# A change to a kernel

A Trainium2 kernel in Tile for eight cores. Each change is traced through the code before it is run; then its result is given, and at the end why.

## The inputs

From the reference program:

~~~python
D_MODEL = 1024
BATCH = 1
SEQ = 1024
DEPTH = 1
CHUNK = 64
CONV_WIDTH = 512
CONV_GROUPS = 8
CONV_TAPS = 3
N_HEADS = 8
HEAD_DIM = 64
ATTN_WIDTH = N_HEADS * HEAD_DIM
D_FF = 4 * D_MODEL
Q_BLOCK = 128
N_MOD = 6
EPS = 1e-6
IN_COLS = 3 * CONV_WIDTH + 3 * ATTN_WIDTH + 2 * D_MODEL
kernel_name = "hybrid_shortconv_stickbreaking_block"
_drawn_inputs = setup_float32
def setup_float32(seed: int = 0) -> dict:
    key = jax.random.key(0)
    ks = jax.random.split(key, 16)
    f32 = jnp.float32
    L, D = DEPTH, D_MODEL
    def nrm(k, shape, fan_in):
        return jax.random.normal(k, shape, f32) * (fan_in ** -0.5)
    def gain(k):
        return 1.0 + 0.05 * jax.random.normal(k, (L, D), f32)
    return {
        "x": jax.random.normal(ks[0], (BATCH, SEQ, D), f32),
        "c": jax.random.normal(ks[1], (BATCH, D), f32),
        "w_ada": nrm(ks[2], (L, D, N_MOD * D), D) * 0.5,
        "b_ada": 0.01 * jax.random.normal(ks[3], (L, N_MOD * D), f32),
        "g_pre_mix": gain(ks[4]),
        "g_post_mix": gain(ks[5]),
        "g_pre_mlp": gain(ks[6]),
        "g_post_mlp": gain(ks[7]),
        "w_in": nrm(ks[8], (L, D, IN_COLS), D),
        "conv_w": nrm(ks[9], (L, CONV_TAPS, CONV_WIDTH), CONV_TAPS),
        "w_proj_conv": nrm(ks[10], (L, CONV_WIDTH, D), CONV_WIDTH),
        "w_proj_attn": nrm(ks[11], (L, ATTN_WIDTH, D), ATTN_WIDTH),
        "w_out": nrm(ks[12], (L, D, D), D),
        "w_mlp_in": nrm(ks[13], (L, D, D_FF), D),
        "w_mlp_out": nrm(ks[14], (L, D_FF, D), D_FF),
    }
def setup_float32(seed=0):
    import zlib
    import numpy as np
    out = dict(_drawn_inputs(seed))
    spreads = {}
    factors = {'b_ada': 3.55, 'g_post_mlp': 2.777}
    for name, (base, spread) in spreads.items():
        noise = np.random.default_rng([zlib.crc32(name.encode()), seed]).standard_normal(out[name].shape)
        drawn = base * np.exp(spread * noise) if base else spread * noise
        out[name] = __import__('jax').numpy.asarray(drawn.astype(out[name].dtype))
    for name, factor in factors.items():
        out[name] = (out[name] * factor).astype(out[name].dtype)
    return out
def setup_inputs():
    return {k: jnp.asarray(v).astype(jnp.bfloat16) for k, v in setup_float32(0).items()}
~~~

## The kernel

This version passes the check below.

~~~python
from contextlib import ExitStack
from concourse import mybir, bass
import concourse.tile as tile
from concourse.libnrt import PhysicalAddress, get_dma_mask_from_physical, logical_to_physical_core_id
ACT = mybir.ActivationFunctionType
ALU = mybir.AluOpType
AX = mybir.AxisListType
BF = mybir.dt.bfloat16
F32 = mybir.dt.float32
ET = mybir.EngineType
G8 = [list(range(8))]
SH = ("core_a", "core_b", "hbm")
EPS = 1e-6
NEG = 30000.0
def input_shard_spec():
    return {
        "x": (None, SH, None),
        "w_ada": (None, SH, None),
        "c": (None, SH),
        "conv_w": (None, None, SH),
        "w_mlp_in": (None, None, "hbm"),
        "w_mlp_out": (None, "hbm", None),
    }
def kernel(tc, ins, outs):
    nc = tc.nc
    x_in = ins["x"][0]
    out = outs[0][0]
    es = ExitStack()
    with es:
        sb = es.enter_context(tc.sbuf_pool(name="sb", bufs=1))
        ps = es.enter_context(tc.psum_pool(name="ps", bufs=1))
        es1 = ExitStack()
        s1 = es1.enter_context(tc.sbuf_pool(name="s1", bufs=1))
        es.enter_context(tc.manual_schedule(engines={ET.PE, ET.Activation, ET.DVE, ET.Pool, ET.SP}))
        def mm_tile(name):
            return ps.tile([128, 512], F32, name=name, tag="mm", bufs=2)
        def zz_tile(name):
            return ps.tile([128, 512], F32, name=name, tag="zz", bufs=4)
        def tp_tile(name):
            return ps.tile([128, 8, 128], BF, name=name, tag="tp", bufs=1)
        def acc_tile(name):
            return ps.tile([128, 512], F32, name=name, tag="acc", bufs=1)
        def small(name, n=1, dt=F32):
            return sb.tile([128, n], dt, name=name)
        def slot(m):
            return 2 * (m % 4) + m // 4
        xr = s1.tile([128, 1024], BF, name="xr")
        nc.sync.dma_start(out=xr[:], in_=x_in)
        wada = s1.tile([128, 6144], BF, name="wada")
        wa_in = ins["w_ada"][0]
        cT = small("cT", 1, BF)
        nc.scalar.dma_start(out=cT[:], in_=ins["c"][:, :].rearrange("b p -> p b"))
        nc.scalar.dma_start(out=wada[:, 1024:2048], in_=wa_in[:, 1024:2048])
        w_in = ins["w_in"][0]
        wraw = s1.tile([128, 8, 640], BF, name="wraw")
        gates = []
        def wcol(s):
            d = nc.sync.dma_start(out=wraw[:, :, 64 * s:64 * s + 64], in_=w_in[:, bass.ds(pid * 64 + 512 * s, 64)].rearrange("(k p) n -> p k n", p=128))
            while gates:
                after(d, gates.pop(), "gate")
        pid = nc.sync.partition_id()
        wcol(3)
        wcol(2)
        epst = small("epst")
        nc.gpsimd.memset(epst[:], EPS)
        dsq = small("dsq")
        nc.scalar.activation(dsq[:], epst[:], ACT.Sqrt)
        ones = small("ones", 128, BF)
        nc.gpsimd.memset(ones[:], 1.0)
        cst = sb.tile([128, 512], BF, name="cst")
        ident = cst[:, 0:128]
        ntri = cst[:, 128:256]
        nones = cst[:, 256:384]
        maskb = cst[:, 384:512]
        nc.gpsimd.affine_select(ident, ones[:], [[-1, 128]], ALU.is_equal, 0.0, base=0, channel_multiplier=1)
        nc.gpsimd.memset(nones, -1.0)
        nc.gpsimd.affine_select(ntri, nones, [[-1, 128]], ALU.is_ge, 0.0, base=0, channel_multiplier=1)
        nc.gpsimd.memset(maskb, -NEG)
        nc.gpsimd.affine_select(maskb, maskb, [[-1, 128]], ALU.is_ge, 0.0, base=0, channel_multiplier=1)
        prm = s1.tile([128, 128], BF, name="prm")
        nc.vector.memset(prm[:], 0.0)
        prm2 = s1.tile([128, 128], BF, name="prm2")
        nc.vector.memset(prm2[:], 0.0)
        nc.sync.dma_start(out=prm[0:48, :], in_=ins["b_ada"][0].rearrange("(j p) -> j p", p=128))
        nc.sync.dma_start(out=prm[48:56, :], in_=ins["g_pre_mix"][0].rearrange("(j p) -> j p", p=128))
        wcol(4)
        nc.sync.dma_start(out=prm2[0:8, :], in_=ins["g_pre_mlp"][0].rearrange("(j p) -> j p", p=128))
        wcol(5)
        chain = []
        depth = [4]
        def hold():
            gates.append(nc.gpsimd.nop())
        def after(d, inst, why):
            tc.add_manual_dep(d.ins, inst.ins.name, mybir.DependencyInfo(mybir.DependencyClass.Sync, mybir.DependencyReason.DATA), reason=why)
        def bulk(dst, src):
            d = nc.sync.dma_start(out=dst, in_=src)
            while gates:
                after(d, gates.pop(), "gate")
            if len(chain) >= depth[0]:
                after(d, chain[-depth[0]], "throttle")
            chain.append(d)
        zcol = small("zcol", 128, BF)
        nc.vector.memset(zcol[:], 0.0)
        onesm = small("onesm", 128, BF)
        nc.gpsimd.memset(onesm[:], 1.0 / 128.0)
        eps2 = small("eps2")
        nc.gpsimd.memset(eps2[:], EPS * EPS)
        mgA = sb.tile([128, 9, 8], F32, name="mgA")
        mgS = sb.tile([128, 9, 8], F32, name="mgS")
        mgB = sb.tile([128, 8, 32], F32, name="mgB")
        HK = [(0, 1), (1, 1), (2, 1), (3, 1), (4, 2), (6, 2)]
        hTq = [s1.tile([128, 8, n, 128], BF, name="hT%d" % k0) for k0, n in HK]
        def hk(k):
            i = max(i for i, (k0, n) in enumerate(HK) if k0 <= k)
            return hTq[i], k - HK[i][0]
        tG = [sb.tile([128, 8, 2, 64], BF, name="tG%d" % w) for w in range(2)]
        Ec = sb.tile([64, 8, 128], BF, name="Ec")
        Ea = sb.tile([64, 8, 128], BF, name="Ea")
        junk = s1.tile([128, 1024], BF, name="junk")
        ssh = small("ssh", 2)
        sse = small("sse")
        rsx = small("rsx")
        nc.scalar.activation(junk[:, 0:512], xr[:, 0:512], ACT.Square, scale=1.0 / 32.0, accum_out=ssh[:, 0:1])
        nc.vector.scalar_tensor_tensor(junk[:, 512:1024], xr[:, 512:1024], 1.0 / 1024.0, xr[:, 512:1024], ALU.mult, ALU.mult, accum_out=ssh[:, 1:2])
        nc.vector.tensor_scalar(sse[:], ssh[:, 1:2], EPS, None, ALU.add)
        nc.scalar.activation(rsx[:], ssh[:, 0:1], ACT.Sqrt, bias=sse[:])
        nc.vector.reciprocal(rsx[:], rsx[:])
        mpA = mm_tile("mpA")
        msA = small("msA", 16)
        dg = small("dg", 128, BF)
        def keep_warm(n, w=512):
            warm = acc_tile("warm")
            for _ in range(n):
                if w <= 128:
                    nc.tensor.matmul(warm[:, 0:w], lhsT=zcol[:], rhs=zcol[:, 0:w], start=True, stop=True)
                else:
                    nc.tensor.matmul(warm[:, 0:w], lhsT=ident, rhs=cst[:, 0:w], start=True, stop=True)
        keep_warm(22, 128)
        xrp = ps.tile([128, 8, 128], BF, name="xrp", tag="zz", bufs=4)
        xrT = sb.tile([128, 8, 128], BF, name="xrT")
        for k in range(8):
            nc.tensor.transpose(xrp[:, slot(k), :], xr[:, k * 128:(k + 1) * 128], ident)
        for j in range(8, 16):
            nc.tensor.matmul(mpA[:, j:j + 1], lhsT=wada[:, j * 128:(j + 1) * 128], rhs=cT[:], start=True, stop=True)
        nc.vector.tensor_scalar(dg[:], ident, rsx[:], None, ALU.mult)
        nc.vector.tensor_copy(msA[:, 8:16], mpA[:, 8:16])
        keep_warm(3, 128)
        xp = [zz_tile("xp") for _ in range(2)]
        xT = s1.tile([128, 8, 128], BF, name="xT")
        for k in range(8):
            nc.tensor.matmul(xp[k // 4][:, (k % 4) * 128:(k % 4 + 1) * 128], lhsT=xr[:, k * 128:(k + 1) * 128], rhs=dg[:], start=True, stop=True)
        def xevac(k0, n, eng):
            dst = xT[:, k0:k0 + n, :].rearrange("p k t -> p (k t)")
            src = xp[k0 // 4][:, (k0 % 4) * 128:(k0 % 4 + n) * 128]
            eng(dst, src)
        xevac(0, 1, nc.vector.tensor_copy)
        xevac(1, 1, nc.scalar.copy)
        xevac(2, 2, nc.vector.tensor_copy)
        xevac(4, 4, nc.scalar.copy)
        nc.scalar.copy(xrT[:], xrp[:])
        prmT_ps = mm_tile("prmT_ps")
        nc.tensor.matmul(prmT_ps[:, 0:128], lhsT=prm[:], rhs=ident, start=True, stop=True)
        prmT = small("prmT", 128)
        nc.vector.tensor_copy(prmT[:], prmT_ps[:, 0:128])
        nc.vector.tensor_scalar(mgA[:, 8, :], prmT_ps[:, 8:16], 1.0, None, ALU.add)
        nc.vector.tensor_copy(mgS[:, 8, :], prmT_ps[:, 0:8])
        cs = ExitStack()
        cc = cs.enter_context(tc.collective(replica_groups=G8, shared_outs=[mgA[:, 0:8, :], mgS[:, 0:8, :]] + [t[:] for t in hTq] + [mgB[:], tG[0][:], tG[1][:], Ec[:], Ea[:]], sems=12))
        sA, sB, sAt, sGA, sGB, sS = cc.sems[:6]
        sC = sB
        sX = cc.sems[6:12]
        iA = cc.remote_dma_broadcast_einops(mgA[:, 0:8, :], msA[:, 8:16], remote_sem=sA, repeat="R p f -> S p R f")
        iX = []
        def xsend(i):
            k0, n = HK[i]
            iX.append(cc.remote_dma_broadcast_einops(hTq[i][:].rearrange("p r k t -> p r (k t)"), xT[:, k0:k0 + n, :].rearrange("p k t -> p (k t)"), remote_sem=sX[i], repeat="R p f -> S p R f"))
        xsend(0)
        xsend(1)
        hold()
        wsh = nc.sync.dma_start(out=wada[:, 0:1024], in_=wa_in[:, 0:1024])
        after(wsh, gates.pop(), "gate")
        for i in range(2, 5):
            xsend(i)
        cc.wait_inc(sA, iA, acquire=[mgA[:, 0:8, :]])
        keep_warm(8)
        def mod_sum(mg, lo, n, nm):
            md = small("md" + nm, n)
            nc.vector.tensor_reduce(md[:], mg[:].rearrange("p r j -> p j r"), axis=AX.X, op=ALU.add)
            nc.vector.tensor_tensor(md[:], md[:], prmT[:, lo:lo + n], ALU.add)
            return md
        md1 = small("md1", 8)
        nc.vector.tensor_reduce(md1[:], mgA[:].rearrange("p r j -> p j r"), axis=AX.X, op=ALU.add)
        gs1 = small("gs1", 8)
        nc.vector.tensor_tensor(gs1[:], md1[:], prmT[:, 48:56], ALU.mult)
        sh1 = small("sh1", 8, BF)
        mdS = small("mdS", 8)
        for i in range(3):
            cc.wait_inc(sX[i], iX[i], acquire=[hTq[i][:]])
        def shift_send():
            mpS = acc_tile("mpS")
            for j in range(8):
                nc.tensor.matmul(mpS[:, j:j + 1], lhsT=wada[:, j * 128:(j + 1) * 128], rhs=cT[:], start=True, stop=True)
            nc.vector.tensor_copy(msA[:, 0:8], mpS[:, 0:8])
            iS = cc.remote_dma_broadcast_einops(mgS[:, 0:8, :], msA[:, 0:8], remote_sem=sS, repeat="R p f -> S p R f")
            xsend(5)
            hold()
            for i in range(3, 5):
                cc.wait_inc(sX[i], iX[i], acquire=[hTq[i][:]])
            cc.wait_inc(sS, iS, acquire=[mgS[:, 0:8, :]])
            cc.wait_inc(sX[5], iX[5], acquire=[hTq[5][:]])
            nc.vector.tensor_reduce(mdS[:], mgS[:].rearrange("p r j -> p j r"), axis=AX.X, op=ALU.add)
            nc.vector.tensor_copy(sh1[:], mdS[:])
            late_loads()
        wt = s1.tile([128, 8, 640], BF, name="wt")
        def wscale(k, lo, hi, act=False, pool=False):
            if act:
                nc.scalar.activation(wt[:, k, lo:hi], wraw[:, k, lo:hi], ACT.Copy, scale=gs1[:, k:k + 1])
            elif pool:
                nc.gpsimd.tensor_scalar(wt[:, k, lo:hi], wraw[:, k, lo:hi], gs1[:, k:k + 1], None, ALU.mult)
            else:
                nc.vector.tensor_scalar(wt[:, k, lo:hi], wraw[:, k, lo:hi], gs1[:, k:k + 1], None, ALU.mult)
        wscale(0, 128, 256)
        wscale(1, 128, 256)
        wscale(0, 256, 384, act=True)
        wscale(1, 256, 384, act=True)
        for k in range(2, 8):
            wscale(k, 128, 384, act=(k % 4 == 2))
        dsp = small("dsp")
        nc.scalar.activation(dsp[:], epst[:], ACT.Softplus)
        wpc = sb.tile([128, 4, 1024], BF, name="wpc")
        wpa = sb.tile([128, 4, 1024], BF, name="wpa")
        wo = sb.tile([128, 8, 1024], BF, name="wo")
        w1 = ins["w_mlp_in"][0]
        w2 = ins["w_mlp_out"][0]
        NG = 4
        wis, wos = [], []
        loads = []
        def load_group(g, pool, bufs):
            a = pool.tile([128, 8, 512], BF, name="wi", tag="w8", bufs=bufs)
            b = pool.tile([128, 4, 1024], BF, name="wmo", tag="w8", bufs=bufs)
            wis.append(a)
            wos.append(b)
            for h in range(4):
                bulk(a[:, 2 * h:2 * h + 2, :], w1[256 * h:256 * (h + 1), g * 512:(g + 1) * 512].rearrange("(k p) n -> p k n", p=128))
                yield
            for h in range(4):
                bulk(b[:, h:h + 1, :], w2[g * 512 + 128 * h:g * 512 + 128 * (h + 1), :].rearrange("(k p) n -> p k n", p=128))
                yield
        def load(n):
            for _ in range(n):
                while loads and next(loads[0], "end") == "end":
                    loads.pop(0)
        def late_loads():
            wcol(0)
            wcol(1)
            nc.sync.dma_start(out=prm2[8:16, :], in_=ins["g_post_mix"][0].rearrange("(j p) -> j p", p=128))
            nc.sync.dma_start(out=prm2[16:24, :], in_=ins["g_post_mlp"][0].rearrange("(j p) -> j p", p=128))
            for i in range(2):
                nc.sync.dma_start(out=prm2[32:35, 64 * i:64 * i + 64], in_=ins["conv_w"][0])
            nc.sync.dma_start(out=wraw[:, :, 384:640], in_=w_in[:, bass.ds(pid * 256 + 3072, 256)].rearrange("(k p) n -> p k n", p=128))
            for q in range(4):
                bulk(wada[:, 2048 + 1024 * q:3072 + 1024 * q], wa_in[:, 2048 + 1024 * q:3072 + 1024 * q])
            for dst, nm in ((wpc, "w_proj_conv"), (wpa, "w_proj_attn")):
                for h in range(4):
                    bulk(dst[:, h:h + 1, :], ins[nm][0][128 * h:128 * (h + 1), :].rearrange("(s p) n -> p s n", p=128))
            for h, n in [(0, 1), (1, 1), (2, 1), (3, 1), (4, 1), (5, 1), (6, 2)]:
                bulk(wo[:, h:h + n, :], ins["w_out"][0][128 * h:128 * (h + n), :].rearrange("(k p) n -> p k n", p=128))
            loads.extend([load_group(0, sb, 4), load_group(1, sb, 4)])
            load(6)
        bias = small("bias", 5)
        bq = small("bq")
        bg = small("bg", 2)
        def biasmm(gs):
            pb = acc_tile("pb")
            for g in gs:
                for k in range(8):
                    nc.tensor.matmul(pb[:, g:g + 1], lhsT=wraw[:, k, g * 128:(g + 1) * 128], rhs=sh1[:, k:k + 1], start=(k == 0), stop=(k == 7))
            for lo, hi in ((0, 1), (1, 3), (3, 5)):
                if lo in gs:
                    nc.vector.tensor_copy(bias[:, lo:hi], pb[:, lo:hi])
        def hx(k, c):
            t, i = hk(k)
            return t[:, 4 * c:4 * c + 4, i, :]
        def proj(p, g, c, ks):
            for k in ks:
                nc.tensor.matmul(p[:], lhsT=wt[:, k, g * 128:(g + 1) * 128], rhs=hx(k, c), start=(k == 0), stop=(k == 7))
        qT = s1.tile([128, 1024], BF, name="qT")
        nc.gpsimd.memset(qT[64:128, :], 0.0)
        kvT = s1.tile([128, 1024], BF, name="kvT")
        vN = s1.tile([128, 8, 128], BF, name="vN")
        nc.gpsimd.memset(vN[:, :, 64:128], 0.0)
        bS = s1.tile([128, 512], BF, name="bS")
        uS = s1.tile([128, 1024], BF, name="uS")
        vc = s1.tile([128, 514], BF, name="vc")
        nc.vector.memset(vc[0:64, 0:2], 0.0)
        H = [slice(0, 512), slice(512, 1024)]
        p1 = [None, None]
        p2 = [None, None]
        for c in range(2):
            mk = zz_tile if c == 0 else mm_tile
            p1[c], p2[c] = mk("p1"), mk("p2")
        for k in range(4):
            for c in range(2):
                proj(p1[c], 1, c, [k])
            for c in range(2):
                proj(p2[c], 2, c, [k])
            if k == 2:
                shift_send()
        for k in range(8):
            wscale(k, 0, 128, pool=True)
        for k in range(8):
            wscale(k, 384, 640, pool=True)
        def u_evac(c):
            nc.vector.tensor_scalar(uS[64:128, H[c]], p1[c][0:64, :], bias[0:64, 1:2], None, ALU.add)
        def kv_evac(c):
            nc.vector.tensor_scalar(kvT[:, H[c]], p2[c][:], bias[:, 2:3], None, ALU.add)
        for c in range(2):
            proj(p1[c], 1, c, range(4, 6))
            proj(p2[c], 2, c, range(4, 6))
        biasmm([1, 2])
        nc.vector.tensor_scalar(bq[:], bias[:, 1:2], 0.125, None, ALU.mult)
        for c in range(2):
            proj(p1[c], 1, c, range(6, 8))
            nc.scalar.activation(qT[0:64, H[c]], p1[c][64:128, :], ACT.Identity, bias=bq[64:128, :], scale=0.125)
            proj(p2[c], 2, c, range(6, 8))
            kv_evac(c)
            if c == 0:
                u_evac(0)
        prmT2_ps = tp_tile("prmT2_ps")
        nc.tensor.transpose(prmT2_ps[:, 0, :], prm2[:], ident)
        prmT2 = small("prmT2", 128)
        oC = s1.tile([64, 1024], BF, name="oC")
        tg = [sb.tile([128, 8, 2, 64], BF, name="tg%d" % w) for w in range(2)]
        msB = small("msB", 32)
        incs = {}
        tanhs = []
        phase = {"exp": False}
        def vN_make(c):
            vp = tp_tile("vp")
            for t in range(4 * c, 4 * c + 4):
                nc.tensor.transpose(vp[:, t, :], kvT[:, t * 128:(t + 1) * 128], ident)
            ts = slice(4 * c, 4 * c + 4)
            nc.vector.tensor_copy(vN[:, ts, 0:64], vp[:, ts, 64:128])
        mpBt = []
        mpj = list(range(32))
        def modb_mm(n):
            if not mpBt:
                mpBt.append(ps.tile([128, 512], F32, name="mpB", tag="tp", bufs=1))
            for _ in range(n):
                j = mpj.pop(0)
                nc.tensor.matmul(mpBt[0][:, j:j + 1], lhsT=wada[:, (16 + j) * 128:(17 + j) * 128], rhs=cT[:], start=True, stop=True)
        def f_modb():
            nc.vector.tensor_copy(msB[:], mpBt[0][:, 0:32])
            incs["B"] = cc.remote_dma_broadcast_einops(mgB[:], msB[:], remote_sem=sB, repeat="R p f -> S p R f")
            cc.wait_inc(sB, incs["B"] + incs["C"], acquire=[Ec[:], mgB[:]])
        p0 = [None, None]
        def f_p0(c, n):
            def run():
                if n == 0:
                    p0[c] = mm_tile("p0")
                proj(p0[c], 0, c, range(2 * n, 2 * n + 2))
            return run
        def p0_evac(c):
            P = slice(64 * c, 64 * c + 64)
            nc.vector.scalar_tensor_tensor(vc[P, 2:514], p0[c][64:128, :], bias[64:128, 0:1], uS[64:128, H[c]], ALU.add, ALU.mult)
            nc.vector.tensor_scalar(bS[P, :], p0[c][0:64, :], bias[0:64, 0:1], None, ALU.add)
        def conv_taps():
            nc.vector.tensor_copy(vc[64:128, 0:2], vc[0:64, 512:514])
            ya = s1.tile([128, 512], BF, name="ya")
            yb = s1.tile([128, 512], BF, name="yb")
            nc.vector.tensor_scalar(ya[:], vc[:, 2:514], prmT2[:, 34:35], None, ALU.mult)
            nc.vector.scalar_tensor_tensor(yb[:], vc[:, 1:513], prmT2[:, 33:34], ya[:], ALU.mult, ALU.add)
            nc.vector.scalar_tensor_tensor(ya[:], vc[:, 0:512], prmT2[:, 32:33], yb[:], ALU.mult, ALU.add)
            for c in range(2):
                P = slice(64 * c, 64 * c + 64)
                nc.vector.tensor_tensor(oC[:, H[c]], ya[P, :], bS[P, :], ALU.mult)
            incs["C"] = cc.remote_dma_broadcast_einops(Ec[:], oC[:].rearrange("p (s f) -> p s f", s=8), remote_sem=sC, rearrange="R p S f -> S p R f")
        def f_wg():
            biasmm([0, 3, 4])
            nc.vector.tensor_scalar(bg[:], bias[:, 3:5], 0.5, None, ALU.mult)
        pgs = {}
        def f_pg(w, j, n):
            def run():
                if n == 0:
                    pgs[w, j] = mm_tile("pg")
                for k in range(2 * n, 2 * n + 2):
                    t, i = hk(k)
                    nc.tensor.matmul(pgs[w, j][:], lhsT=wt[:, k, 384 + 128 * j:512 + 128 * j], rhs=t[:, :, i, 64 * w:64 * w + 64], start=(k == 0), stop=(k == 7))
                if n == 3:
                    tanhs.append((w, j))
                    if phase["exp"]:
                        flush_tanh()
            return run
        def flush_tanh():
            while tanhs:
                w, j = tanhs.pop(0)
                nc.scalar.activation(tg[w][:, :, j, :], pgs[w, j][:].rearrange("p (s t) -> p s t", s=8), ACT.Tanh, bias=bg[:, j:j + 1], scale=0.5)
        def gates_send(w):
            return cc.remote_dma_broadcast_einops(tG[w][:].rearrange("p r j t -> p r (j t)"), tg[w][:].rearrange("p s j t -> p s (j t)"), remote_sem=(sGA, sGB)[w], rearrange="R p S f -> S p R f")
        mods = []
        gs2 = small("gs2", 8)
        vcols = []
        def modvecs():
            md2 = mod_sum(mgB, 16, 32, "b")
            nc.vector.scalar_tensor_tensor(gs2[:], md2[:, 16:24], 1.0, prmT2[:, 0:8], ALU.add, ALU.mult)
            for lo, gcol, sc in ((0, 8, 0.5), (24, 16, 1.0)):
                v = small("v%d" % gcol, 8)
                nc.vector.scalar_tensor_tensor(v[:].rearrange("p (i h) -> p h i", h=2), md2[:, lo:lo + 8].rearrange("p (h i) -> p h i", h=2), sc, prmT2[:, gcol:gcol + 8].rearrange("p (h i) -> p h i", h=2), ALU.mult, ALU.mult)
                vcols.append(v)
            mods.append(md2)
        fillers = [f_p0(c, n) for c in range(2) for n in range(4)]
        fillers += [f_pg(w, j, n) for w in range(2) for j in range(2) for n in range(4)]
        def fill(n):
            for _ in range(n):
                if fillers:
                    fillers.pop(0)()
        sp, Ss, zs, ats, po = {}, {}, {}, {}, {}
        oS = s1.tile([64, 1024], BF, name="oS")
        def qlo(i, c):
            return max(0, 128 * (i - 4 * c))
        def zt(i, c):
            p = zz_tile("pz")
            lo = qlo(i, c)
            diag = i >= 4 * c
            nc.tensor.matmul(p[:, lo:512], lhsT=kvT[:, i * 128:(i + 1) * 128], rhs=qT[:, c * 512 + lo:(c + 1) * 512], start=True, stop=not diag)
            if diag:
                nc.tensor.matmul(p[:, lo:lo + 128], lhsT=ident, rhs=maskb, start=False, stop=True)
            s = s1.tile([128, 512], BF, name="sp", tag="sp", bufs=8)
            nc.scalar.activation(s[:, lo:512], p[:, lo:512], ACT.Softplus)
            zs[i, c], sp[i, c] = p, s
            last = 4 * c + 3
            if i == last - 1:
                Ss[i, c] = sp[last, c]
            elif i < last - 1:
                S = s1.tile([128, 512], BF, name="S", tag="S", bufs=6)
                l1, l2 = qlo(i + 1, c), qlo(i + 2, c)
                if l2 > l1:
                    nc.vector.tensor_copy(S[:, l1:l2], sp[i + 1, c][:, l1:l2])
                nc.vector.tensor_tensor(S[:, l2:512], Ss[i + 1, c][:, l2:512], sp[i + 1, c][:, l2:512], ALU.add)
                Ss[i, c] = S
        def tri(i, c):
            p = zs[i, c]
            lo = qlo(i, c)
            last = 4 * c + 3
            nc.tensor.matmul(p[:, lo:512], lhsT=ntri, rhs=sp[i, c][:, lo:512], start=False, stop=(i == last), skip_group_check=True)
            if i < last:
                l1 = qlo(i + 1, c)
                nc.tensor.matmul(p[:, l1:512], lhsT=nones, rhs=Ss[i, c][:, l1:512], start=False, stop=True, skip_group_check=True)
            a = s1.tile([128, 512], BF, name="aT", tag="aT", bufs=4)
            nc.scalar.activation(a[:, lo:512], p[:, lo:512], ACT.Exp)
            ats[i, c] = a
        def av(i, c):
            lo = qlo(i, c)
            if i == 4 * c + 3:
                po[c] = acc_tile("po")
            nc.tensor.matmul(po[c][:, lo:512], lhsT=vN[:, i, :], rhs=ats[i, c][:, lo:512], start=(i == 4 * c + 3), stop=(i == 0), skip_group_check=True)
            if i == 0:
                nc.vector.tensor_copy(oS[:, H[c]], po[c][0:64, :])
        P1 = [(i, 0) for i in (3, 2, 1, 0)]
        P2 = [(i, 1) for i in (7, 6, 5, 4)]
        P3 = [(i, 1) for i in (3, 2, 1, 0)]
        def exp_on(on):
            phase["exp"] = on
            if on:
                flush_tanh()
        u_evac(1)
        for t in P1[:2]:
            zt(*t)
        f_wg()
        for t in P1[2:]:
            zt(*t)
        nc.vector.tensor_copy(prmT2[:], prmT2_ps[:, 0, :])
        fill(4)
        for t in P1:
            tri(*t)
        p0_evac(0)
        vN_make(0)
        fill(2)
        for n, (t, u) in enumerate(zip(P1, P2)):
            av(*t)
            zt(*u)
        vN_make(1)
        fill(2)
        p0_evac(1)
        for t in P2:
            tri(*t)
        conv_taps()
        fill(2)
        for n, (t, u) in enumerate(zip(P2, P3)):
            modb_mm(4)
            av(*t)
            modb_mm(4)
            zt(*u)
        f_modb()
        fill(2)
        for t in P3[:2]:
            tri(*t)
        exp_on(True)
        for t in P3[2:]:
            tri(*t)
        fill(4)
        modvecs()
        Ec2 = sb.tile([128, 4, 128], BF, name="Ec2")
        Ea2 = sb.tile([128, 4, 128], BF, name="Ea2")
        def pair_sum(e2, e):
            ev = e[:].rearrange("p (s two) f -> p s two f", two=2)
            for h in range(2):
                nc.vector.tensor_copy(e2[64 * h:64 * h + 64], ev[:, :, h, :])
        pair_sum(Ec2, Ec)
        for t in P3:
            av(*t)
        iAt = cc.remote_dma_broadcast_einops(Ea[:], oS[:].rearrange("p (s f) -> p s f", s=8), remote_sem=sAt, rearrange="R p S f -> S p R f")
        iGA = gates_send(0)
        hold()
        load(100)
        shx = sb.tile([128, 8, 64], BF, name="shx")
        gsx = sb.tile([128, 8, 64], BF, name="gsx")
        nc.gpsimd.tensor_copy(shx[:].rearrange("p (i h) t -> p i h t", h=2), mods[0][:, 8:16].rearrange("p (h i) -> p i h", h=2).unsqueeze(3).to_broadcast([128, 4, 2, 64]))
        nc.gpsimd.tensor_copy(gsx[:].rearrange("p (i h) t -> p i h t", h=2), gs2[:].rearrange("p (h i) -> p i h", h=2).unsqueeze(3).to_broadcast([128, 4, 2, 64]))
        cc.wait_inc(sGA, iGA, acquire=[tG[0][:]])
        cc.wait_inc(sAt, iAt, acquire=[Ea[:]])
        def wk(name, dt=F32, n=512):
            return sb.tile([128, n], dt, name=name, tag=name, bufs=1)
        def m3(ap):
            return ap.rearrange("p (m t) -> p m t", t=64)
        def colb(v, lo, n):
            return v[:, lo:lo + n].unsqueeze(2).to_broadcast([128, n, 64])
        def rowb(v, n):
            return v[:, 0:64].unsqueeze(1).to_broadcast([128, n, 64])
        def ymm(E, wgt, w):
            p = zz_tile("py")
            for m in range(8):
                for q in range(4):
                    nc.tensor.matmul(p[:, m * 64:(m + 1) * 64], lhsT=wgt[:, q, m * 128:(m + 1) * 128], rhs=E[:, q, 64 * w:64 * w + 64], start=(q == 0), stop=(q == 3))
            return p
        def gate(w, i):
            return tG[w][:, 4 * i:4 * i + 4, :, :].rearrange("p r j t -> p (r j) t")
        m1, mT, pm, sqA, sqX, um, st, x1T, gx, h2T, sd, es_, e4, Ds = ({} for _ in range(14))
        HH = [slice(0, 256), slice(256, 512)]
        def merge_c(w, p):
            m1[w] = wk("m1", BF)
            nc.vector.scalar_tensor_tensor(m3(m1[w][:]), gate(w, 0), 1.0, m3(p[:]), ALU.add, ALU.mult)
        def merge_a(w, p):
            m2 = wk("m2", BF)
            mT[w] = wk("mT", BF)
            for h in range(2):
                nc.vector.scalar_tensor_tensor(m3(m2[:, HH[h]]), gate(w, 1)[:, 4 * h:4 * h + 4, :], 1.0, m3(p[:, HH[h]]), ALU.add, ALU.mult)
            for h in range(2):
                nc.vector.tensor_tensor(mT[w][:, HH[h]], m1[w][:, HH[h]], m2[:, HH[h]], ALU.add)
        def wout(w):
            pm[w] = [zz_tile("pm"), zz_tile("pm")]
            for m in (0, 4, 1, 5, 2, 6, 3, 7):
                for k in range(8):
                    s_ = slot(m)
                    nc.tensor.matmul(pm[w][s_ // 4][:, (s_ % 4) * 64:(s_ % 4 + 1) * 64], lhsT=wo[:, k, m * 128:(m + 1) * 128], rhs=mT[w][:, k * 64:(k + 1) * 64], start=(k == 0), stop=(k == 7))
        def c1(w):
            sqA[w] = wk("sqA%d" % w, BF)
            um[w] = wk("um", BF)
            for h in range(2):
                nc.scalar.activation(sqA[w][:, HH[h]], pm[w][h][:, 0:256], ACT.Square, scale=0.5 / 32.0)
                nc.vector.tensor_tensor(m3(um[w][:, HH[h]]), m3(pm[w][h][:, 0:256]), colb(vcols[0], 4 * h, 4), ALU.mult)
        def stat(w, q, extra=None, hook=None):
            st[w] = acc_tile("st")
            for m in range(8):
                if hook is not None and m % 4 == 0:
                    hook(m // 4)
                nc.tensor.matmul(st[w][:, 0:64], lhsT=ones[:], rhs=q[:, m * 64:(m + 1) * 64], start=(m == 0), stop=(m == 7 and extra is None))
            if extra is not None:
                nc.tensor.matmul(st[w][:, 0:64], lhsT=onesm[:], rhs=extra[:], start=False, stop=True)
        def dup(t):
            return t[:].rearrange("p (two t) -> p two t", two=2)
        def stdup(w):
            return st[w][:, 0:64].unsqueeze(1).to_broadcast([128, 2, 64])
        def c3a(w):
            sd[w] = small("sd%d" % w, 128, BF)
            es_[w] = small("es%d" % w, 64, BF)
            nc.scalar.activation(dup(sd[w]), stdup(w), ACT.Sqrt, bias=epst[:])
            nc.scalar.activation(es_[w][:], st[w][:, 0:64], ACT.Identity, bias=eps2[:], scale=EPS)
        def c3(w):
            t = wk("xs", BF)
            x1T[w] = wk("x1T%d" % w, BF)
            sqX[w] = wk("sqX%d" % w, BF)
            for h in range(2):
                nc.vector.tensor_tensor(m3(t[:, HH[h]]), xrT[:, 4 * h:4 * h + 4, 64 * w:64 * w + 64], rowb(sd[w], 4), ALU.mult)
            for h in range(2):
                nc.vector.tensor_tensor(m3(x1T[w][:, HH[h]]), m3(t[:, HH[h]]), m3(um[w][:, HH[h]]), ALU.add)
                nc.scalar.activation(sqX[w][:, HH[h]], x1T[w][:, HH[h]], ACT.Square, scale=1.0 / 32.0)
        def c3g(w):
            gx[w] = wk("gx", BF)
            nc.vector.tensor_tensor(m3(gx[w][:]), m3(x1T[w][:]), gsx[:], ALU.mult)
        def c5(w):
            D = small("D%d" % w, 128, BF)
            Ds[w] = D
            nc.scalar.activation(dup(D), stdup(w), ACT.Sqrt)
            t = wk("xs", BF)
            h2T[w] = wk("h2T%d" % w, BF)
            for h in range(2):
                nc.vector.tensor_tensor(m3(t[:, HH[h]]), shx[:, 4 * h:4 * h + 4, :], rowb(D, 4), ALU.mult)
            for h in range(2):
                nc.vector.tensor_tensor(m3(h2T[w][:, HH[h]]), m3(t[:, HH[h]]), m3(gx[w][:, HH[h]]), ALU.add)
        def sqrt_table():
            nc.scalar.activation(dsq[:], epst[:], ACT.Sqrt)
        x1n = [sb.tile([128, 512], BF, name="x1n%d" % w) for w in range(2)]
        nat = {}
        def natural(w):
            nat[w] = tp_tile("tx")
            def hook(h):
                if h == 0:
                    for i in range(4):
                        nc.tensor.transpose(nat[w][:, i, :], x1T[w][:, i * 128:(i + 1) * 128], ident)
            return hook
        def natural_evac(w):
            stn = acc_tile("stn")
            for i, v in enumerate((sd[w], Ds[w])):
                nc.tensor.matmul(stn[:, i:i + 1], lhsT=v[:], rhs=onesm[:, 0:1], start=True, stop=True)
            sn = small("sn%d" % w, 2)
            e4[w] = small("e4%d" % w)
            nc.vector.reciprocal(sn[:, 0:1], stn[:, 0:1])
            nc.vector.tensor_copy(sn[:, 1:2], stn[:, 1:2])
            nc.vector.tensor_tensor(sn[:, 1:2], sn[:, 1:2], sn[:, 1:2], ALU.mult)
            nc.vector.scalar_tensor_tensor(e4[w][:], sn[:, 1:2], EPS, sn[:, 1:2], ALU.mult, ALU.mult)
            nc.scalar.activation(x1n[w][:], nat[w][:, 0:4, :].rearrange("p m t -> p (m t)"), ACT.Copy, scale=sn[:, 0:1])
        pycA = ymm(Ec2, wpc, 0)
        fill(6)
        pair_sum(Ea2, Ea)
        merge_c(0, pycA)
        pyaA = ymm(Ea2, wpa, 0)
        fill(100)
        iGB = gates_send(1)
        sqrt_table()
        merge_a(0, pyaA)
        wout(0)
        pycB = ymm(Ec2, wpc, 1)
        c1(0)
        stat(0, sqA[0])
        pyaB = ymm(Ea2, wpa, 1)
        cc.wait_inc(sGB, iGB, acquire=[tG[1][:]])
        cs.close()
        es1.close()
        s2 = es.enter_context(tc.sbuf_pool(name="s2", bufs=1, reuse_waits="tile"))
        load(100)
        loads.extend(load_group(g, s2, 4) for g in range(2, NG))
        load(100)
        fin = [s2.tile([128, 8, 512], BF, name="fin%d" % i) for i in range(2)]
        h2P = [s2.tile([128, 512], BF, name="h2P%d" % i) for i in range(2)]
        FR = [s2.tile([128, 512], BF, name="FR%d" % i) for i in range(2)]
        FS = [s2.tile([128, 512], BF, name="FS%d" % i) for i in range(2)]
        cf = es.enter_context(tc.collective(replica_groups=G8, shared_outs=[f[:] for f in h2P + FR + fin], sems=10))
        def pair_inc():
            incs_ = set()
            for r in range(8):
                a_ = logical_to_physical_core_id(r, 0, trn_type="TRN2")
                b_ = logical_to_physical_core_id(r ^ 1, 0, trn_type="TRN2")
                incs_.add(bin(get_dma_mask_from_physical(a_, b_)).count("1"))
            assert len(incs_) == 1
            return incs_.pop()
        def pair_send(dst, src, sem):
            for arm in tc.SwitchCoreId([ET.Pool], n=256):
                me = arm.logical % 8
                mate = logical_to_physical_core_id(arm.logical - me + (me ^ 1), arm.pa.node_id, trn_type="TRN2")
                tgt = PhysicalAddress.from_phys(mate)
                cf.remote_dma(dst[:], src[:], remote_sem=sem, pid=tgt.pnc, routing_id=tgt.rid, dma_engine_mask=get_dma_mask_from_physical(arm.pa.phys, tgt.phys))
        def pair_wait(dst, sem):
            cf.wait_inc(sem, pair_inc(), acquire=[dst[:]])
        c3a(0)
        merge_c(1, pycB)
        c3(0)
        PTM = (5, 3)
        stat(0, sqX[0], es_[0], natural(0))
        merge_a(1, pyaB)
        c3g(0)
        c5(0)
        pair_send(h2P[0], h2T[0], cf.sems[0])
        wout(1)
        c1(1)
        natural_evac(0)
        ffs = {}
        pT = {"a": [mm_tile("pT0") for _ in range(2)]}
        def hsrc(w):
            return {"a": h2T, "b": h2T, "p": h2P, "q": h2P}[w]["apbq".index(w) // 2]
        def mlp_in(g, w):
            p = zz_tile("pff")
            for j in range(4):
                for k in range(8):
                    nc.tensor.matmul(p[:, j * 64:(j + 1) * 64], lhsT=wis[g][:, k, j * 128:(j + 1) * 128], rhs=hsrc(w)[:, slot(k) * 64:(slot(k) + 1) * 64], start=(k == 0), stop=(k == 7))
            rl = s2.tile([128, 256], BF, name="rl", tag="rl", bufs=2)
            nc.scalar.activation(rl[:], p[:, 0:256], ACT.Relu)
            f = s2.tile([128, 256], BF, name="ff", tag="ff", bufs=5)
            nc.vector.tensor_tensor(f[:], rl[:], rl[:], ALU.mult)
            ffs[g, w] = f
        def ptc(w, m):
            m = slot(m)
            if w in "pq":
                return pT[w][0][:, m * 64:(m + 1) * 64]
            b, i = (0, m) if m < PTM[0] else (1, m - PTM[0])
            return pT[w][b][:, i * 64:(i + 1) * 64]
        def mlp_out(g, w):
            f = ffs[g, w]
            firsts = (0,) if w in "pq" else (0, PTM[0])
            for m in (0, 4, 1, 5, 2, 6, 3, 7):
                for j in range(4):
                    nc.tensor.matmul(ptc(w, m), lhsT=wos[g][:, j, m * 128:(m + 1) * 128], rhs=f[:, j * 64:(j + 1) * 64], start=(g == 0 and j == 0 and slot(m) in firsts), stop=(g == NG - 1 and j == 3), skip_group_check=True)
        def partial_send(w):
            i = "pq".index(w)
            p = pT.pop(w)[0]
            nc.vector.tensor_copy(FS[i][:, 0:256], p[:, 0:256])
            nc.scalar.copy(FS[i][:, 256:512], p[:, 256:512])
            pair_send(FR[i], FS[i], cf.sems[2 + i])
        def inject(w):
            i = "ab".index(w)
            pair_wait(FR[i], cf.sems[2 + i])
            n = 64 * PTM[0]
            nc.tensor.matmul(pT[w][0][:, 0:n], lhsT=ident, rhs=FR[i][:, 0:n], start=False, stop=True, skip_group_check=True)
            nc.tensor.matmul(pT[w][1][:, 0:512 - n], lhsT=ident, rhs=FR[i][:, n:512], start=False, stop=True, skip_group_check=True)
        outr = out.rearrange("(r p) f -> p r f", p=128)
        sqT = {}
        oU = {}
        summed = []
        def inject_dve():
            pair_wait(FR[0], cf.sems[2])
            n = 64 * PTM[0]
            sm_ = s2.tile([128, 512], BF, name="sumA")
            nc.vector.tensor_tensor(sm_[:, 0:n], pT["a"][0][:, 0:n], FR[0][:, 0:n], ALU.add)
            nc.vector.tensor_tensor(sm_[:, n:512], pT["a"][1][:, 0:512 - n], FR[0][:, n:512], ALU.add)
            summed.append(sm_)
        def tail_evac(w):
            sqT[w] = s2.tile([128, 9, 64], BF, name="sqT", tag="sqT", bufs=2)
            oU[w] = s2.tile([128, 8, 64], BF, name="oU", tag="oU", bufs=2)
            R = (slice(0, PTM[0]), slice(PTM[0], 8))
            def src(b):
                if w == 0:
                    return summed[0][:].rearrange("p (m t) -> p m t", t=64)[:, R[b], :]
                return pT["ab"[w]][b][:, 0:64 * PTM[b]].rearrange("p (m t) -> p m t", t=64)
            def sq_(b):
                nc.scalar.activation(sqT[w][:, R[b], :], src(b), ACT.Square, scale=1.0 / 32.0)
            def ou_(b):
                nc.vector.tensor_tensor(oU[w][:, R[b], :], src(b), vcols[1][:, R[b]].unsqueeze(2).to_broadcast([128, PTM[b], 64]), ALU.mult)
            sq_(0)
            nc.gpsimd.tensor_copy(sqT[w][:, 8, :], sqT[w][:, 0, :])
            ou_(0)
            sq_(1)
            ou_(1)
        def tail_send(w):
            st = acc_tile("st")
            tpt = tp_tile("tpt")
            def tr(i):
                nc.tensor.transpose(tpt[:, i, :], oU[w][:, 2 * i:2 * i + 2, :].rearrange("p s t -> p (s t)"), ident)
            def sm(s_, n):
                nc.tensor.matmul(st[:, 0:1], lhsT=sqT[w][:, s_:s_ + 2, :].rearrange("p s t -> p (s t)"), rhs=ones[:, 0:1], start=(n == 0), stop=(n == 7))
            for n, s_ in enumerate((0, 1, 2, 3, 4, 5, 6, 7)):
                sm(s_, n)
            for i in range(4):
                tr(i)
            sf = small("sf%d" % w)
            rf = small("rf%d" % w)
            nc.scalar.activation(sf[:], st[:, 0:1], ACT.Sqrt, bias=e4[w][:])
            nc.vector.reciprocal(rf[:], sf[:])
            f = fin[w]
            Q = [slice(0, 256), slice(256, 512)]
            tflat = tpt[:, 0:4, :].rearrange("p m t -> p (m t)")
            for q in Q:
                nc.vector.scalar_tensor_tensor(f[:, 0, q], tflat[:, q], rf[:], x1n[w][:, q], ALU.mult, ALU.add)
            pcs = [(q, h) for q in Q for h in range(2)] if w else [(slice(0, 512), h) for h in range(2)]
            s0 = (4, 6)[w]
            W = slice(64 * w, 64 * w + 64)
            HP = [slice(0, 64), slice(64, 128)]
            for arm in tc.SwitchCoreId([ET.Pool, ET.SP], n=256):
                me = arm.logical % 8
                base = arm.logical - me
                root = logical_to_physical_core_id(base, arm.pa.node_id, trn_type="TRN2")
                tgt = PhysicalAddress.from_phys(root)
                mask = get_dma_mask_from_physical(arm.pa.phys, tgt.phys)
                if me == 0:
                    cf.wait_entry_barrier(synchronizes=[f[:]])
                    inc = sum(bin(get_dma_mask_from_physical(logical_to_physical_core_id(base + r, arm.pa.node_id, trn_type="TRN2"), tgt.phys)).count("1") for r in range(1, 8))
                    first = 0
                    for i, (q, h) in enumerate(pcs):
                        cf.wait_inc(cf.sems[s0 + i], inc, acquire=[f[HP[h], first:8, q]])
                        nc.sync.dma_start(out=outr[W, first:8, 512 * h + q.start:512 * h + q.stop], in_=f[HP[h], first:8, q])
                else:
                    for i, (q, h) in enumerate(pcs):
                        cf.remote_dma(f[HP[h], me, q], f[HP[h], 0, q], remote_sem=cf.sems[s0 + i], pid=tgt.pnc, routing_id=tgt.rid, dma_engine_mask=mask)
        A, B = 0, 1
        def stats1():
            stat(1, sqA[1])
            c3a(1)
            c3(1)
            c3g(1)
        def stats2():
            stat(1, sqX[1], es_[1], natural(1))
            c5(1)
            pair_send(h2P[1], h2T[1], cf.sems[1])
        def evac_a():
            tail_evac(A)
            for f in fin:
                nc.vector.memset(f[:, 0, 0:2], 0.0)
        ops = {
            "s1": stats1,
            "s2": stats2,
            "n1": lambda: natural_evac(1),
            "wp": lambda: pair_wait(h2P[0], cf.sems[0]),
            "wq": lambda: pair_wait(h2P[1], cf.sems[1]),
            "sp": lambda: partial_send("p"),
            "sq": lambda: partial_send("q"),
            "ja": inject_dve,
            "jb": lambda: inject("b"),
            "eA": evac_a,
            "tA": lambda: tail_send(A),
        }
        plan = "ia0 s1 ia1 oa0 wp ip0 oa1 ip1 s2 op0 ia2 op1 ip2 n1 oa2 ia3 op2 ip3 oa3 op3 wq sp iq0 iq1 oq0 iq2 ja eA oq1 iq3 tA oq2 ib0 oq3 sq ib1 ob0 ib2 ob1 ib3 jb ob2 ob3"
        for op in plan.split():
            if op in ops:
                ops[op]()
                continue
            g, w = int(op[2]), op[1]
            if op[0] == "i":
                mlp_in(g, w)
            else:
                if g == 0 and w != "a":
                    pT[w] = [mm_tile("pT1") for _ in range(2)] if w == "b" else [zz_tile("pT2")]
                mlp_out(g, w)
        tail_evac(B)
        tail_send(B)
~~~

## The check

Each version is built for the chip and then run in the instruction-level simulator with its race detector on. The run must end, and the outputs must be finite and agree with the reference within bounds. A version can fail by a data race, a semaphore race, a deadlock, NaN or inf, wrong values, a read of memory that it has not written, or a refusal by the build. The simulator fills memory that was never written with NaN and refuses most reads of bytes that still belong to an earlier tile. Tile gives a tile its slot at its first write; tiles of one tag take their slots in the order in which the code first writes them, while other ready work may be reordered; a deadlock over slots is found when the kernel is built.

## Change 1, to the kernel above

~~~diff
--- before.py
+++ after.py
@@ -65,6 +65,22 @@
         nc.gpsimd.memset(epst[:], EPS)
         dsq = small("dsq")
         nc.scalar.activation(dsq[:], epst[:], ACT.Sqrt)
+        mgA = sb.tile([128, 9, 8], F32, name="mgA")
+        mgS = sb.tile([128, 9, 8], F32, name="mgS")
+        mgB = sb.tile([128, 8, 32], F32, name="mgB")
+        HK = [(0, 1), (1, 1), (2, 1), (3, 1), (4, 2), (6, 2)]
+        hTq = [s1.tile([128, 8, n, 128], BF, name="hT%d" % k0) for k0, n in HK]
+        def hk(k):
+            i = max(i for i, (k0, n) in enumerate(HK) if k0 <= k)
+            return hTq[i], k - HK[i][0]
+        tG = [sb.tile([128, 8, 2, 64], BF, name="tG%d" % w) for w in range(2)]
+        Ec = sb.tile([64, 8, 128], BF, name="Ec")
+        Ea = sb.tile([64, 8, 128], BF, name="Ea")
+        cs = ExitStack()
+        cc = cs.enter_context(tc.collective(replica_groups=G8, shared_outs=[mgA[:, 0:8, :], mgS[:, 0:8, :]] + [t[:] for t in hTq] + [mgB[:], tG[0][:], tG[1][:], Ec[:], Ea[:]], sems=12))
+        sA, sB, sAt, sGA, sGB, sS = cc.sems[:6]
+        sC = sB
+        sX = cc.sems[6:12]
         ones = small("ones", 128, BF)
         nc.gpsimd.memset(ones[:], 1.0)
         cst = sb.tile([128, 512], BF, name="cst")
@@ -105,17 +121,6 @@
         nc.gpsimd.memset(onesm[:], 1.0 / 128.0)
         eps2 = small("eps2")
         nc.gpsimd.memset(eps2[:], EPS * EPS)
-        mgA = sb.tile([128, 9, 8], F32, name="mgA")
-        mgS = sb.tile([128, 9, 8], F32, name="mgS")
-        mgB = sb.tile([128, 8, 32], F32, name="mgB")
-        HK = [(0, 1), (1, 1), (2, 1), (3, 1), (4, 2), (6, 2)]
-        hTq = [s1.tile([128, 8, n, 128], BF, name="hT%d" % k0) for k0, n in HK]
-        def hk(k):
-            i = max(i for i, (k0, n) in enumerate(HK) if k0 <= k)
-            return hTq[i], k - HK[i][0]
-        tG = [sb.tile([128, 8, 2, 64], BF, name="tG%d" % w) for w in range(2)]
-        Ec = sb.tile([64, 8, 128], BF, name="Ec")
-        Ea = sb.tile([64, 8, 128], BF, name="Ea")
         junk = s1.tile([128, 1024], BF, name="junk")
         ssh = small("ssh", 2)
         sse = small("sse")
@@ -142,8 +147,8 @@
             nc.tensor.transpose(xrp[:, slot(k), :], xr[:, k * 128:(k + 1) * 128], ident)
         for j in range(8, 16):
             nc.tensor.matmul(mpA[:, j:j + 1], lhsT=wada[:, j * 128:(j + 1) * 128], rhs=cT[:], start=True, stop=True)
+        nc.vector.tensor_copy(msA[:, 8:16], mpA[:, 8:16])
         nc.vector.tensor_scalar(dg[:], ident, rsx[:], None, ALU.mult)
-        nc.vector.tensor_copy(msA[:, 8:16], mpA[:, 8:16])
         keep_warm(3, 128)
         xp = [zz_tile("xp") for _ in range(2)]
         xT = s1.tile([128, 8, 128], BF, name="xT")
@@ -154,21 +159,16 @@
             src = xp[k0 // 4][:, (k0 % 4) * 128:(k0 % 4 + n) * 128]
             eng(dst, src)
         xevac(0, 1, nc.vector.tensor_copy)
-        xevac(1, 1, nc.scalar.copy)
-        xevac(2, 2, nc.vector.tensor_copy)
-        xevac(4, 4, nc.scalar.copy)
-        nc.scalar.copy(xrT[:], xrp[:])
         prmT_ps = mm_tile("prmT_ps")
         nc.tensor.matmul(prmT_ps[:, 0:128], lhsT=prm[:], rhs=ident, start=True, stop=True)
         prmT = small("prmT", 128)
         nc.vector.tensor_copy(prmT[:], prmT_ps[:, 0:128])
         nc.vector.tensor_scalar(mgA[:, 8, :], prmT_ps[:, 8:16], 1.0, None, ALU.add)
         nc.vector.tensor_copy(mgS[:, 8, :], prmT_ps[:, 0:8])
-        cs = ExitStack()
-        cc = cs.enter_context(tc.collective(replica_groups=G8, shared_outs=[mgA[:, 0:8, :], mgS[:, 0:8, :]] + [t[:] for t in hTq] + [mgB[:], tG[0][:], tG[1][:], Ec[:], Ea[:]], sems=12))
-        sA, sB, sAt, sGA, sGB, sS = cc.sems[:6]
-        sC = sB
-        sX = cc.sems[6:12]
+        xevac(1, 1, nc.scalar.copy)
+        xevac(2, 2, nc.vector.tensor_copy)
+        xevac(4, 4, nc.scalar.copy)
+        nc.scalar.copy(xrT[:], xrp[:])
         iA = cc.remote_dma_broadcast_einops(mgA[:, 0:8, :], msA[:, 8:16], remote_sem=sA, repeat="R p f -> S p R f")
         iX = []
         def xsend(i):
@@ -194,18 +194,16 @@
         nc.vector.tensor_tensor(gs1[:], md1[:], prmT[:, 48:56], ALU.mult)
         sh1 = small("sh1", 8, BF)
         mdS = small("mdS", 8)
-        for i in range(3):
+        for i in range(5):
             cc.wait_inc(sX[i], iX[i], acquire=[hTq[i][:]])
         def shift_send():
             mpS = acc_tile("mpS")
             for j in range(8):
                 nc.tensor.matmul(mpS[:, j:j + 1], lhsT=wada[:, j * 128:(j + 1) * 128], rhs=cT[:], start=True, stop=True)
             nc.vector.tensor_copy(msA[:, 0:8], mpS[:, 0:8])
+            xsend(5)
             iS = cc.remote_dma_broadcast_einops(mgS[:, 0:8, :], msA[:, 0:8], remote_sem=sS, repeat="R p f -> S p R f")
-            xsend(5)
             hold()
-            for i in range(3, 5):
-                cc.wait_inc(sX[i], iX[i], acquire=[hTq[i][:]])
             cc.wait_inc(sS, iS, acquire=[mgS[:, 0:8, :]])
             cc.wait_inc(sX[5], iX[5], acquire=[hTq[5][:]])
             nc.vector.tensor_reduce(mdS[:], mgS[:].rearrange("p r j -> p j r"), axis=AX.X, op=ALU.add)
@@ -253,11 +251,11 @@
         def late_loads():
             wcol(0)
             wcol(1)
+            nc.sync.dma_start(out=wraw[:, :, 384:640], in_=w_in[:, bass.ds(pid * 256 + 3072, 256)].rearrange("(k p) n -> p k n", p=128))
             nc.sync.dma_start(out=prm2[8:16, :], in_=ins["g_post_mix"][0].rearrange("(j p) -> j p", p=128))
             nc.sync.dma_start(out=prm2[16:24, :], in_=ins["g_post_mlp"][0].rearrange("(j p) -> j p", p=128))
             for i in range(2):
                 nc.sync.dma_start(out=prm2[32:35, 64 * i:64 * i + 64], in_=ins["conv_w"][0])
-            nc.sync.dma_start(out=wraw[:, :, 384:640], in_=w_in[:, bass.ds(pid * 256 + 3072, 256)].rearrange("(k p) n -> p k n", p=128))
             for q in range(4):
                 bulk(wada[:, 2048 + 1024 * q:3072 + 1024 * q], wa_in[:, 2048 + 1024 * q:3072 + 1024 * q])
             for dst, nm in ((wpc, "w_proj_conv"), (wpa, "w_proj_attn")):
@@ -304,7 +302,7 @@
                 proj(p1[c], 1, c, [k])
             for c in range(2):
                 proj(p2[c], 2, c, [k])
-            if k == 2:
+            if k == 3:
                 shift_send()
         for k in range(8):
             wscale(k, 0, 128, pool=True)
@@ -326,8 +324,6 @@
             kv_evac(c)
             if c == 0:
                 u_evac(0)
-        prmT2_ps = tp_tile("prmT2_ps")
-        nc.tensor.transpose(prmT2_ps[:, 0, :], prm2[:], ident)
         prmT2 = small("prmT2", 128)
         oC = s1.tile([64, 1024], BF, name="oC")
         tg = [sb.tile([128, 8, 2, 64], BF, name="tg%d" % w) for w in range(2)]
@@ -469,10 +465,12 @@
         f_wg()
         for t in P1[2:]:
             zt(*t)
-        nc.vector.tensor_copy(prmT2[:], prmT2_ps[:, 0, :])
         fill(4)
         for t in P1:
             tri(*t)
+        prmT2_ps = tp_tile("prmT2_ps")
+        nc.tensor.transpose(prmT2_ps[:, 0, :], prm2[:], ident)
+        nc.vector.tensor_copy(prmT2[:], prmT2_ps[:, 0, :])
         p0_evac(0)
         vN_make(0)
         fill(2)
~~~

### Trace

1. Hunks in order.
 - The tiles `mgA`, `mgS`, `mgB`, `hTq`, `tG`, `Ec`, `Ea`, and the collective `cc` with its 12 semaphores, move up to just after the `dsq` activation.
 - The `msA[:, 8:16]` copy swaps with `dg` on DVE.
 - The `prmT` work moves ahead of three `xevac` calls and the `xrT` copy.
 - The waits on `sX[3]` and `sX[4]` leave `shift_send` for the earlier loop, now `range(5)`.
 - `xsend(5)` precedes `iS`.
 - The `wraw[:, :, 384:640]` load precedes four small `prm2` loads.
 - `shift_send` runs at k == 3 instead of 2.
 - The `prm2` transpose (tag `tp`) and its copy move to after the P1 `tri` calls.

2. Early collective. Could a name be missing or a tile lack a slot? `small`, `sb`, `s1` and `G8` exist by then, and `hk` uses only `HK` and `hTq`. `hTq`, `mgB`, `tG`, `Ec` and `Ea` had no write before the collective in the old text either, so entering it is enough to place them. `mgA` and `mgS` formerly had row 8 written first, but only `[:, 0:8, :]` is shared; DVE's later writes to `[:, 8, :]` are other bytes. No earlier access to any shared tile exists that entry could overtake. `sC = sB` and `sX = cc.sems[6:12]` keep their indices.

3. DVE order around `msA`. PE does `keep_warm(22, 128)`, eight transposes, eight `mpA` matmuls, `keep_warm(3, 128)`, then the `xp` matmuls that read `dg`. DVE's copy now waits for `mpA`, hence for the `wada[:, 1024:2048]` load, before making `dg`. Does `mpA` need `dg`? It reads `wada` and `cT` only, so there is no loop.

4. `prmT` before `xevac(2,2)`. PE issues the `prmT_ps` matmul after all eight `xp` matmuls. It reads `prm`, loaded on SP before the gated `wsh`. DVE runs `xevac(0,1)`, three `prmT` operations, then `xevac(2,2)`. Could SP be waiting on Pool, which waits on that evacuation? `wsh` waits for the nop after `xsend(1)`, but both `prm` loads, `wcol(4)` and `wcol(5)` come earlier on SP. The chain is acyclic. Tag `mm` has two slots, taken by `mpA` and `prmT_ps` in the old order. ACT and DVE reads of the `xp[0]` bank remain ordered by Tile's bank tracking.

5. Pool waits. Issue order is now `iA`, sends 0 and 1, nop, sends 2 to 4, wait `sA`, waits `sX[0]` to `sX[4]`. First trip: i=0 acquires `hT0` with `iX[0]`. Middle: i=2. Last: i=4 acquires `hT4` (k=4,5). Every core issues send 4 before its first wait, and send 4 needs only `xevac(4,4)` on ACT, so no core waits for a send behind a peer's wait. The list `iX` holds five entries then; `iX[5]` is appended by `xsend(5)` before its wait. Each `sX[i]` has one sending round, so reversing `xsend(5)` and `iS` mixes no counts.

6. Reads of `hTq` after the k == 3 move. k=0..3 read tiles 0..3, all acquired before the loop. k=4,5 read tile 4, also acquired. k=6,7 read tile 5, acquired inside `shift_send`, which precedes both calls. `mpS` follows the last `warm` tile in the single `acc` slot, and `pb` comes after it, as in the earlier sequence. PE reaches `mpS` after k=3, which needs `wt` for k=3 from DVE; that `wscale` precedes the `msA[:, 0:8]` copy on DVE. `iS` reads columns 0:8, disjoint from the bytes of `iA`.

7. SP reordering. The nop from the second `hold()` still gates `wcol(0)`. The moved `wraw` load and the `prm2` loads touch separate bytes, and none has an earlier reader to wait for. The first pool-side `wscale` over 384:640 is written after the load.

8. `prm2` transpose. Does an early reader of `prmT2` remain above it? The fillers run before it are `f_p0(0, 0..3)`, which read `wt` and `hTq`; `f_wg` reads `wraw` and `sh1`. First readers are `conv_taps` and `modvecs`, both later. The `tp` sequence stays `prmT2_ps`, `vp`, `vp`, `mpB`, with one slot. DVE's copy frees it before `p0_evac(0)`; PE's `vp` transposes wait for that copy, and the copy needs only an earlier PE transpose. DVE's S sums for P1 precede it, so `tri` cannot wait behind it. A `tri` accumulation sits in `zz` banks, untouched by the transpose, whose bit clearing the Trainium skill confines to its own bank.

9. Weighing. No data, slot or semaphore cycle was found, and every moved read follows its writer. The riskiest access is the k=3 projection before `shift_send`; the loop `for i in range(5)` acquires `hTq[3]` first. The forecast is a pass, with residual doubt over the collective's early entry.

Verdict before the run: it passes the check (chance of passing: 89 in 100).

### Result

The version passed the check.

## Why change 1 passed

A near version failed with a data race:

~~~text
concourse.bass_interp.WorkerRaceCondition: Worker process crashed during simulation: 1 (exit code 1), 2 (exit code 1), 3 (exit code 1)
Worker 1 raised bass_rust.RaceCondition: Multi-core race on hT3_126: prior op issued by core 2, current op issued by core 0 (detected on core 0)
READ(hT3_126) without proper synchronization with prior op WRITE(hT3_126) that updates collective_9_88 to 4, but this READ only waited on collective_9_88 >= 0.
[cut]
~~~

From that version to this one:

~~~diff
--- before.py
+++ after.py
@@ -195,5 +195,5 @@
         sh1 = small("sh1", 8, BF)
         mdS = small("mdS", 8)
-        for i in range(3):
+        for i in range(5):
             cc.wait_inc(sX[i], iX[i], acquire=[hTq[i][:]])
         def shift_send():
@@ -205,6 +205,4 @@
             iS = cc.remote_dma_broadcast_einops(mgS[:, 0:8, :], msA[:, 0:8], remote_sem=sS, repeat="R p f -> S p R f")
             hold()
-            for i in range(3, 5):
-                cc.wait_inc(sX[i], iX[i], acquire=[hTq[i][:]])
             cc.wait_inc(sS, iS, acquire=[mgS[:, 0:8, :]])
             cc.wait_inc(sX[5], iX[5], acquire=[hTq[5][:]])
~~~

The place that could most easily have broken is the k=3 projection, which reads `hTq[3]` through `hx(3, c)`. The change moves `shift_send()` from `if k == 2:` to `if k == 3:`, so anything declared inside it now comes after that read.

The rule is a settled fact of the tools: `cc.wait_inc` executes nothing by default. It makes this core's later accesses of the `acquire=` buffers wait for the count. A read traced before the declaration therefore does not wait for that count.

In the passing version `for i in range(5):` declares `sX[3]` on `hTq[3]` and `sX[4]` on `hTq[4]` before any projection. `hTq[5]` is acquired inside `shift_send()`, ahead of `range(6, 8)`.

The near version declared only `range(3)` early and left `range(3, 5)` inside `shift_send()`. Its message fits exactly: a READ of `hT3_126` on core 0 "only waited on collective_9_88 >= 0", against core 2's WRITE that raises the semaphore to 4. The lines that differ are those two loops. In the kernel before the change, the call at k == 2 put the same `range(3, 5)` loop ahead of the k=3 read.

On a chip. No chip run of this version is shown, and a pass in the simulator leaves that open.

The trace in hindsight. Step 9 decided it, with step 6: `for i in range(5)` acquires `hTq[3]` before the k=3 read. Step 5 is false in "Pool waits" and "Every core issues send 4 before its first wait": these `wait_inc` calls put no wait on Pool where they stand. They hold later accesses to the acquired buffers and what waits for those accesses, and `iA` and sends 0 to 4 stand ahead of `xsend(5)` and `iS` on Pool, so here the order of sends against them cannot block a peer. The other counts hold on recounting: eight `mpA` matmuls, three `prmT` operations on DVE, four small `prm2` loads, `HK[4]` covering k=4 and 5. Step 2's "entering it is enough to place them" was an inference about the builder; the pass settles the doubt about early entry for this build.

To carry over. When a call that contains `cc.wait_inc` moves later among the reads it serves, list every buffer in its `acquire=` and check that each one's first read still comes after a declaration.
